# A change to a kernel

A Trainium2 kernel in raw Bass. Each change is traced through the code before it is run; then its result is given, and at the end why.

## The inputs

From the reference program:

~~~python
D_MODEL = 1024
BATCH = 1
SEQ = 256
DEPTH = 2
GDN_HEADS = 8
GDN_DK = 128
GDN_DV = 128
GDN_QK = GDN_HEADS * GDN_DK
GDN_WIDTH = GDN_HEADS * GDN_DV
GDN_CONV_CH = 2 * GDN_QK + GDN_WIDTH
CONV_WIDTH = 5
CHUNK = 64
DIFF_HEADS = 8
DIFF_DH = 64
DIFF_DV = 2 * DIFF_DH
DIFF_QK = DIFF_HEADS * 2 * DIFF_DH
DIFF_WIDTH = DIFF_HEADS * DIFF_DV
Q_BLOCK = 128
ROPE_THETA = 500000.0
ROPE_DIM = DIFF_DH // 4
EPS = 1e-6
_SEG = (GDN_QK, GDN_QK, GDN_WIDTH, 4 * GDN_HEADS, GDN_WIDTH,
        DIFF_QK, DIFF_QK, DIFF_WIDTH, DIFF_WIDTH, D_MODEL, D_MODEL)
N_IN = sum(_SEG)
SPLIT_IDX = tuple(sum(_SEG[:i + 1]) for i in range(len(_SEG) - 1))
DEPTH_2 = 1
MIX_WIDTH = D_MODEL
POOL_WIDTH = MIX_WIDTH // 2
POOL_WINDOWS = (2, 4, 8, 16)
N_POOL_GROUPS = len(POOL_WINDOWS)
POOL_GROUP_DIM = POOL_WIDTH // N_POOL_GROUPS
ATTN_WIDTH = MIX_WIDTH - POOL_WIDTH
HEAD_DIM = 64
N_ATTN_HEADS = ATTN_WIDTH // HEAD_DIM
DILATED_BRANCHES = ((128, 1), (512, 4), (2048, 16))
ATTN_BLOCK = 128
def setup_inputs(seed=0):
    out = dict(first_inputs(seed))
    for name, value in second_inputs(seed + 1).items():
        if name != "x":
            out[name + "_2"] = value
    return out
def setup_inputs(seed=0):
    import zlib
    import numpy as np
    out = dict(_drawn_inputs(seed))
    spreads = {}
    factors = {'diff_subln_w': 3.834,
     'b_router_2': 2.678,
     'b_gate_up_2': 8.0,
     'b_down_2': 8.0,
     'g_ple_2': 7.592}
    for name, (base, spread) in spreads.items():
        noise = np.random.default_rng([zlib.crc32(name.encode()), seed]).standard_normal(out[name].shape)
        drawn = base * np.exp(spread * noise) if base else spread * noise
        out[name] = __import__('jax').numpy.asarray(drawn.astype(out[name].dtype))
    for name, factor in factors.items():
        out[name] = (out[name] * factor).astype(out[name].dtype)
    return out
~~~

## The kernel

This version passes the check below. Parts that the changes do not touch are left out, as marked.

~~~python
import math
from contextlib import ExitStack
import numpy as np
import concourse.bass as bass
from concourse import mybir
F32 = mybir.dt.float32
I32 = mybir.dt.int32
ALU = mybir.AluOpType
ACT = mybir.ActivationFunctionType
AXX = mybir.AxisListType.X
P = 128
S = 256
NT = S // P
D = 1024
KC = D // P
DEPTH = 2
H = 8
PAIRS = 4
NB = 512
CH = 3 * D
CB = CH // P
TAPS = 5
# ... lines 23 to 32 left out
NE = 32
# ... lines 34 to 43 left out
DIFF_SCALE = 64 ** -0.5
C_ID, C_TRI, C_STRICT, C_IOTA, C_LVL = 0, 128, 384, 512, 640
C_M16 = C_LVL + (TOP - 1) * 2 * P
C_BLK = C_M16 + 2 * P
C_ID16 = C_BLK + HALF
C_MISC = C_ID16 + BASE
C_N = C_MISC + 14
V_NORM, V_MIX, V_FFN, V_PLE, V_FIN, V_POOL, V_N = 0, 16, 24, 32, 40, 48, 52
# ... lines 52 to 58 stand in the diff
    i = np.arange(P)[None, :]
    c = np.zeros((P, C_N), np.float32)
    c[:, C_ID:C_ID + P] = j == i
    c[:, C_TRI:C_TRI + P] = j <= i
    c[:, C_TRI + P:C_TRI + 2 * P] = j >= i
    c[:, C_STRICT:C_STRICT + P] = j < i
    c[:, C_IOTA:C_IOTA + P] = i % CAP
    for n in range(TOP - 1):
# ... lines 67 to 102 left out
def block_kernel(nc, a, out):
    ctx = ExitStack()
    with ctx:
        def sb(name, shape, dt=F32):
            return ctx.enter_context(nc.sbuf_tensor(name, shape, dt))
        sems = {}
        def s(name):
            if name not in sems:
# ... lines 111 to 118 stand in the diff
            return next(s(name) for name, signals in ONCE.items() if signal in signals)
        def await_once(eng, signal):
            for name, signals in ONCE.items():
                if signal in signals:
                    eng.wait_ge(s(name), signals.index(signal) + 1)
        class Steps:
            def __init__(self, eng, name):
                self.eng, self.sem, self.base, self.n = eng, s(name), 0, 0
# ... lines 127 to 133 left out
            def link(self, ins):
                self.do(ins)
                self.fence()
# ... lines 137 to 155 left out
        ident = c_main[:, C_ID:C_ID + P]
# ... lines 157 to 194 left out
        def view(at, n):
            return region[:, at:at + n]
# ... lines 197 to 270 left out
        ptok = view(2048, 512).rearrange("p (t c) -> p t c", t=NT)
        pT = view(2560, 512).rearrange("p (k t) -> p k t", k=2)
# ... lines 273 to 283 left out
            return view(at, NT * NE).rearrange("p (t e) -> p t e", t=NT)
        logits, m_gt, m_eq, msk, gates, pre0, pre1, ranks = (te(8128 + 64 * n) for n in range(8))
        top8 = view(8640, 16).rearrange("p (t e) -> p t e", t=NT)
        rt = view(8656, 16)
        gatesT = view(8672, 256)
        rkx = view(8928, 320).rearrange("p (t e) -> p t e", t=NT)
        gx = view(9248, 320).rearrange("p (t e) -> p t e", t=NT)
        rkx_f, gx_f = view(8928, 320), view(9248, 320)
        brow = view(7808, 32)
# ... lines 293 to 298 stand in the diff
        grow_l = view(16768, 1024)
        pb = [ctx.enter_context(nc.psum_tensor(f"bank{n}", [P, NB], F32)) for n in range(8)]
        block = ctx.enter_context(nc.Block())
        LAYER_TILES, seen = [], [0] * SLOTS
        for pos in range(26):
            slot = pos % LAYER_SLOTS
            LAYER_TILES.append((slot, seen[slot]))
            seen[slot] += 1
# ... lines 307 to 334 left out
        lay = "(k p) n -> p k n"
        @block.sync
        def _(sp):
            def load(dst, src, name, **kw):
                sp.dma_start(dst, src, **kw).then_inc(s(name), 16)
            load(c_main[:, C_ID:C_TRI], a["c_main"][:, C_ID:C_TRI], "vec_in")
            load(wk(0)[V_NORM:V_MIX, 0:P], a["norm_w"].rearrange("l (k p) -> (l k) p", p=P), "vec_in")
            for t in range(NT):
                load(x[:, t, :], a["x"][0, t * P:(t + 1) * P, :], "x_in")
            for l in range(DEPTH):
                load(wk(0)[0:TAPS * CB, (1 + l) * P:(2 + l) * P], a["conv_w"][l].rearrange("w (b p) -> (w b) p", p=P), "x_in")
            def gain_rows():
                for row, name in ((V_MIX, "g_mix_2"), (V_FFN, "g_ffn_2"), (V_PLE, "g_ple_2"), (V_FIN, "final_norm_w")):
                    src = a[name] if name != "final_norm_w" else a[name].rearrange("(l n) -> l n", l=1)
                    load(gains[row - V_MIX:row - V_MIX + 8, :], src.rearrange("l (k p) -> (l k) p", p=P), "const_in")
                load(gains[V_POOL - V_MIX:V_N - V_MIX, :], a["pool_scale_2"].rearrange("l (k p) -> (l k) p", p=P), "const_in")
            def wab_in(l, name):
                load(wab[:, l * 256:(l + 1) * 256].rearrange("p (k n) -> p k n", k=KC),
                     a["w_in"][l, :, AB:AB + 4 * H].rearrange(lay, p=P), name)
            read = {}
            def load_tile(dst, src, slot, reader):
                if slot in read:
                    sp.wait_ge(s(read[slot][0]), read[slot][1])
                load(dst, src, f"w_in_slot{slot}")
                read[slot] = reader
            for l in range(DEPTH):
                for pos in range(26):
                    slot = LAYER_TILES[pos][0]
                    load_tile(slot_w(slot), tile_src(l, pos).rearrange(lay, p=P), slot, tile_read(l, pos))
                    if l == 0 and pos == 0:
                        wab_in(0, "wab_in")
                    if l == 0 and pos == 1:
                        load(c_main[:, C_TRI:C_MISC], a["c_main"][:, C_TRI:C_MISC], "const_in")
                        load(rel[0:32, :], a["rel_bias_2"], "const_in")
                        load(bucket, a["c_bucket"], "const_in")
                        gain_rows()
                        wab_in(1, "const_in")
                    if pos == 5:
                        sp.wait_ge(s("gpT_sb"), l + 1)
                        load(rows_scratch, gpT, "rows_stored")
                        sp.wait_ge(s("rows_stored"), 16 * (l + 1))
                        for rows_of, dst, name in ((0, E_all, "g_rows_in"), (4 * H, LT_all, "b_rows_in")):
                            load(dst.rearrange("p h u c -> p (h u c)"),
                                 rows_scratch[rows_of:rows_of + 4 * H, :].rearrange("(o r) c -> o (r c)", o=1).broadcast_to([P, 4 * H * P]), name)
                    if l == 0 and pos == 6:
                        sp.wait_ge(s("bias_rows"), H)
                        for h0, h1 in ((0, 5), (5, H)):
                            load(scratch[h0:h1].rearrange("h p n -> p h n"),
                                 wk(bias_at[h0], h1 - h0).rearrange("p (h n) -> p h n", n=NB), "bias_stored")
            sp.wait_ge(s("z_gated"), 8 * DEPTH)
            load(grow_l, a["final_norm_w"].rearrange("(o n) -> o n", o=1).broadcast_to([P, D]), "fnorm_in")
            for n in range(4):
                c = (n + 1) % 4 * NB
                load_tile(slot_w(MIX_SLOTS[n]), a["w_in_2"][0, :, c:c + NB].rearrange(lay, p=P), MIX_SLOTS[n], ("z2_ps", 2 * (n + 1)))
            read[5] = ("x_added", 4 * DEPTH)
            for n in range(2):
                load_tile(slot_w(MIX_SLOTS[4 + n]), a["w_out_2"][0, :, n * NB:(n + 1) * NB].rearrange(lay, p=P),
                          MIX_SLOTS[4 + n], ("xm_ps", n + 3))
            sp.wait_ge(s("x_added"), 4 * DEPTH)
            load(band, a["c_band"].rearrange("(t p) (g c) -> p t g c", p=P, g=4), "mix_in")
            load(count.rearrange("p (t c) -> p t c", t=NT), a["c_count"].rearrange("(t p) c -> p t c", p=P), "mix_in")
            load(wpool, a["w_pool_2"][0].rearrange("g p c -> p g c"), "mix_in")
            sp.wait_ge(s("bias_stored"), 32)
            sp.wait_ge(s("x_final"), NT)
            for t in range(NT):
                src = bass.AP(scratch.tensor, 255 - t * P, [[NB - 1, P], [P * NB, H], [1, S]])
                load(bias2.rearrange("p (h t k) -> p h t k", h=H, t=NT)[:, :, t, :], src, "mix_in")
            gate_up_src = a["w_gate_up_2"][0].rearrange("e d n -> (e d) n")
            down_src = a["w_down_2"][0].rearrange("e d n -> (e d) n")
            def expert_tile(T, e):
# ... lines 405 to 407 left out
                else:
                    src = down_src[ds(e * D + (j - 4) * 512, 512), :].rearrange("(p k) n -> p (k n)", k=4)
                load(slot_mem(slot), src, f"w_in_slot{slot}")
            for T in range(4):
                sp.wait_ge(s(read[SEQ[T]][0]), read[SEQ[T]][1])
                expert_tile(T, 0)
            await_once(sp, "pooled")
            load(wr, a["w_router_2"][0].rearrange("(k p) e -> p k e", p=P), "ffn_in")
# ... lines 416 to 423 stand in the diff
            load(one_of, a["c_one_of"], "bias_in")
            for T in range(4, 8):
                expert_tile(T, T // 6)
            for T in range(8, 6 * GROUP):
                sp.wait_ge(s("tile_used"), T + 1)
                expert_tile(T, T // 6)
            sp.wait_ge(s("rounds_known"), 1)
            rounds = sp.value_load(rounds_i[0:1, 0:1], min_val=1, max_val=ROUNDS)
            n_groups = sp.snap(rounds * (NE // GROUP))
            with sp.Fori(1, n_groups) as r:
                e = sp.snap(r % (NE // GROUP))
                for T in range(6 * GROUP):
                    sp.wait_ge(s("tile_used"), r * (6 * GROUP) + (T + 1))
                    expert_tile(T, e * GROUP + T // 6)
            n_items = sp.snap(rounds * NE)
            sp.wait_ge(s("tile_used"), n_items * 6 + 1)
            load(slot_mem(SEQ[0])[:, 0:2048].rearrange("p (k n) -> p k n", k=2), a["w_ple_proj_2"][0].rearrange(lay, p=P), f"w_in_slot{SEQ[0]}")
            for n in range(2):
                sp.wait_ge(s("tile_used"), n_items * 6 + (2 + n))
                load(slot_w(SEQ[1 + n]), a["w_ple_gate_2"][0, :, n * NB:(n + 1) * NB].rearrange(lay, p=P), f"w_in_slot{SEQ[1 + n]}")
            sp.wait_ge(s("y_sb"), n_items)
            load(grow_g, a["g_final_2"].rearrange("(o n) -> o n", o=1).broadcast_to([P, D]), "ple_in")
            for u in range(4):
                t, g = divmod(u, 2)
                sp.wait_ge(s("y_final"), u + 1)
                load(out[0][t * P:(t + 1) * P, g * NB:(g + 1) * NB], x[:, t, g * NB:(g + 1) * NB], "stored")
            sp.wait_ge(s("stored"), 16 * 4)
        @block.tensor
        def _(pe):
# ... lines 453 to 456 left out
            def transpose16(src, n, ready=None, bank=0, between=None):
                for t in range(NT):
                    if ready:
                        pe.wait_ge(s(ready[0]), ready[1] + t * ready[2])
                    for kp in range(4):
                        for kk in range(2):
                            last = pe.transpose(pb[bank + kp][:, (2 * kk + t) * P:(2 * kk + t + 1) * P], src(t, 2 * kp + kk), ident)
                        if t == NT - 1:
                            last.then_inc(s("tr_ps"), 1)
                if between:
                    between()
                pe.wait_ge(s("tr_act"), 2 * (n + 1))
                pe.wait_ge(s("tr_dve"), 2 * (n + 1))
            def product(dst, lhs, w, n_k=KC):
                for k in range(n_k):
                    mm = pe.matmul(dst, lhs(k), w(k), start=(k == 0), stop=(k == n_k - 1))
                return mm
# ... lines 474 to 478 left out
            def blk(ap):
                return lambda t, k: ap[:, t, k * P:(k + 1) * P]
            await_once(pe, "ones_set")
            pe.wait_ge(s("vec_in"), 16 * 2)
            pe.transpose(pb[0][:, 0:V_MIX], wk(0)[0:V_MIX, 0:P], ident[0:V_MIX, 0:V_MIX]).then_inc(once("vec_ps"), 1)
            pe.wait_ge(s("x_in"), 16 * (NT + DEPTH))
            for l in range(DEPTH):
                last = pe.transpose(pb[1][:, l * P:l * P + TAPS * CB], wk(0)[0:TAPS * CB, (1 + l) * P:(2 + l) * P],
                                    ident[0:TAPS * CB, 0:TAPS * CB])
            last.then_inc(once("taps_ps"), 1)
            for l in range(DEPTH):
                hb = l * H
                transpose16(blk(x), 3 * l, ("x_added", 4 * l - 2, 2) if l > 0 else None, 4 if l == 0 else 0)
# ... lines 492 to 496 left out
                if l == 0:
                    await_once(pe, "taps_sb")
                else:
                    ab_product()
                for u in range(12):
# ... lines 502 to 505 left out
                    for b in range(2):
                        c = (2 * (u % 2) + b) * P
                        mm = product(pb[u % 4][:, b * S:(b + 1) * S], lambda k: w[:, k, c:c + P], lambda k: hT[:, k, :])
                    mm.then_inc(s("qkv_ps"), 1)
                    if u == 0:
# ... lines 511 to 514 left out
                        for t in range(NT):
                            mm = pe.matmul(pb[4][:, t * P:(t + 1) * P], rr_in[:, t, :], ident, start=True, stop=True)
# ... lines 517 to 533 left out
                    elif l == 0 and u == 3:
                        pe.wait_ge(s("const_in"), 16 * 9)
                        pe.transpose(pb[6][:, 0:V_N - V_MIX], gains, ident[0:V_N - V_MIX, 0:V_N - V_MIX]).then_inc(once("gain_ps"), 1)
                    elif u == 4:
                        pe.wait_ge(s("gp_sb"), l + 1)
                        pe.transpose(pb[5][0:64, P:2 * P], gp, ident).then_inc(s("gpT_ps"), 1)
# ... lines 540 to 553 left out
                for u in range(12):
# ... lines 555 to 561 left out
                    mm = product(pb[u % 4][:, :], lambda k: hT[:, k, t * P:(t + 1) * P], lambda k: w[:, k, :])
# ... lines 563 to 633 left out
                def attention_qk(n):
# ... lines 635 to 639 left out
                    for i, src in enumerate((qb, kb)):
                        for t in range(NT):
                            mm = pe.transpose(pb[4][:, (2 * i + t) * P:(2 * i + t + 1) * P], src[:, t, n * P:(n + 1) * P], ident)
                    mm.then_inc(s("at_qkT_ps"), 1)
                def scores(n):
                    pe.wait_ge(s("at_qkT"), hb + n + 1)
                    if hb + n > 0:
                        pe.wait_ge(s("at_y"), hb + n)
# ... lines 648 to 652 left out
                def kv_rows(n):
                    pe.wait_ge(s("at_qkT"), hb + n + 1)
                    for t in range(NT):
                        pe.transpose(pb[4][:, t * P:(t + 1) * P], head_rows(1, n, t), ident)
                        mm = pe.transpose(pb[4][:, (2 + t) * P:(3 + t) * P], head_rows(2, n, t), ident)
                    mm.then_inc(s("gd_kv_ps"), 1)
                def attention_pT(n):
                    pe.wait_ge(s("at_p"), hb + n + 1)
                    pe.wait_ge(s("gd_vb"), 5 * (hb + n + 1))
                    for kt in range(NT):
                        for t in range(NT):
                            mm = pe.transpose(pb[4][:, (kt * 2 + t) * P:(kt * 2 + t + 1) * P], pm[:, 0, t, kt * P:(kt + 1) * P], ident)
# ... lines 665 to 726 left out
                def feature_pair(bank, w, src, j, b):
                    c = (2 * j + b) * P
                    return product(pb[bank][:, b * S:(b + 1) * S], lambda k: w[:, k, c:c + P], lambda k: src[:, k, :])
# ... lines 730 to 740 left out
                pe.wait_ge(s("at_y"), hb + H)
# ... lines 742 to 749 left out
                transpose16(blk(qb), 3 * l + 2)
# ... lines 751 to 776 left out
            transpose16(blk(x), 6, ("x_added", 4 * DEPTH - 2, 2))
# ... lines 778 to 788 left out
            def turned_qk(i):
# ... lines 790 to 793 left out
                for j in range(4):
                    mm = pe.transpose(pb[4][:, j * P:(j + 1) * P], z2[:, 1 + j // 2, j % 2, i * P:(i + 1) * P], ident)
                mm.then_inc(s("at_qkT_ps"), 1)
# ... lines 797 to 806 left out
            def pair_pT(i):
# ... lines 808 to 810 left out
                for m in range(2):
                    for kt in range(NT):
                        for t in range(NT):
                            c = (kt * 2 + t) * P
                            mm = pe.transpose(pb[(7, 0)[m]][:, c:c + P], p2[i % 2][:, m * 512 + t * S + kt * P:m * 512 + t * S + (kt + 1) * P], ident)
                mm.then_inc(s("at_pT_ps"), 1)
            def pair_out(i):
# ... lines 818 to 821 left out
                else:
                    pe.wait_ge(s("at_y"), n)
                for t in range(NT):
                    for m in range(2):
                        mm = product(pb[1][:, t * P + m * 64:t * P + (m + 1) * 64], lambda kt: aT2[:, m * 4 + kt * 2 + t, :],
                                     lambda kt: z2[:, 3, kt, i * P + m * 64:i * P + (m + 1) * 64], NT)
                mm.then_inc(s("at_o_ps"), 1)
            def turned_out(i):
                pe.wait_ge(s("at_y"), DEPTH * H + i + 1)
                pe.wait_ge(s("at_qkT"), DEPTH * H + PAIRS + i)
                for t in range(NT):
                    mm = pe.transpose(pb[4][:, t * P:(t + 1) * P], bout[:, t * 512 + i * P:t * 512 + (i + 1) * P], ident)
                mm.then_inc(s("at_qkT_ps"), 1)
            def pooling():
# ... lines 836 to 838 left out
                for g in range(4):
                    mm = product(pb[2 + g // 2][:, (g % 2) * S:(g % 2 + 1) * S], lambda t: z2[:, 0, t, g * P:(g + 1) * P],
                                 lambda t: band[:, t, g, :], NT)
                mm.then_inc(once("pool_ps"), 1)
            def pool_mixing():
                await_once(pe, "pooled")
# ... lines 845 to 847 left out
                mm.then_inc(once("pmix_ps"), 1)
            def mix_out(u, parts):
                t, g = divmod(u, 2)
                slot = MIX_SLOTS[4 + g]
                if parts[0] == 0:
                    await_once(pe, "pmixed")
                    if t == 0:
                        pe.wait_ge(s(f"w_in_slot{slot}"), 16 * LOADED[slot])
                    else:
                        pe.wait_ge(s("at_max"), DEPTH * H + PAIRS)
                else:
                    pe.wait_ge(s("at_qkT"), DEPTH * H + PAIRS + parts[-1] - 3)
# ... lines 860 to 887 left out
            pair_pT(2)
            turned_out(0)
            mix_out(2, low)
            pair_out(2)
            turned_out(1)
            mix_out(3, low)
            pair_pT(3)
            turned_out(2)
# ... lines 896 to 901 stand in the diff
            for u in range(4):
                mix_out(u, range(7, 8))
            transpose16(blk(x), 7, ("x_mixed", 2, 2))
            pe.wait_ge(s("ffn_in"), 16 * 3)
# ... lines 906 to 911 stand in the diff
            pe.matmul(pb[1][:, NE:2 * NE], ones[:, :], msk[:, 0, :], start=False, stop=True).then_inc(once("rank_ps"), 1)
            pe.matmul(pb[7][:, 0:NE], ones[:, :], msk[:, 0, :], start=True, stop=False)
            pe.matmul(pb[7][:, 0:NE], ones[:, :], msk[:, 1, :], start=False, stop=True).then_inc(once("count_ps"), 1)
            def gather():
                for t in range(NT):
                    for hf in range(2):
                        mm = pe.matmul(pb[3][hf * 64:(hf + 1) * 64, :], P1[:, t, :], x[:, t, hf * NB:(hf + 1) * NB],
                                       start=(t == 0), stop=(t == 1))
                mm.then_inc(s("gather_ps"), 1)
            def turn_gathered():
                for c in range(4):
                    mm = pe.transpose(pb[3][:, c * P:(c + 1) * P], Xs4[:, c // 2, c % 2, :], ident)
                mm.then_inc(s("XT_ps"), 1)
            def combine():
                for hf in range(2):
                    for t in range(NT):
                        mm = pe.matmul(pb[4 + 2 * t + hf][:, :], CT[hf * 64:(hf + 1) * 64, t, :], ysb[hf * 64:(hf + 1) * 64, :],
                                       start=False, stop=False, skip_group_check=True)
# ... lines 930 to 936 stand in the diff
                mm.then_inc(once("gatesT_ps"), 1)
                await_once(pe, "gatesT")
                for t in range(NT):
                    for g in range(2):
                        pe.matmul(pb[4 + 2 * t + g][:, :], gatesT[0:NE, t * P:(t + 1) * P], biases[0:NE, g * NB:(g + 1) * NB],
                                  start=True, stop=False, skip_group_check=True)
            def expert(r, q):
                i = r * GROUP + q
# ... lines 945 to 950 left out
                pe.wait_ge(s("XT_sb"), i + 1)
# ... lines 952 to 979 left out
                for t in range(NT):
                    mm = pe.transpose(pb[2][:, t * P:(t + 1) * P], Pg[:, t, :], ident)
                mm.then_inc(s("CT_ps"), 1)
                pe.wait_ge(s("act"), i + 1)
                for c in range(4):
                    mm = pe.transpose(pb[0][:, c * P:(c + 1) * P], gm4[:, c, :], ident)
# ... lines 986 to 990 left out
                for j in range(2):
                    wj = weights(4 + j).rearrange("p (k n) -> p k n", k=4)
                    for c in range(4):
                        for hf in range(2):
                            mm = pe.matmul(pb[2][hf * 64:(hf + 1) * 64, :], actT[:, c, j, :], wj[:, c, hf * NB:(hf + 1) * NB],
                                           start=(j == 0 and c == 0), stop=(j == 1 and c == 3))
                    mm.then_inc(s("tile_used"), 1)
            pe.wait_ge(s("onehot"), 1)
# ... lines 999 to 1009 stand in the diff
            n_groups = pe.snap(rounds * (NE // GROUP))
            with pe.Fori(1, n_groups) as r:
                for q in range(GROUP):
                    expert(r, q)
            n_items = pe.snap(rounds * NE)
            per_slot = pe.snap(rounds * (6 * NE // 8))
            def ple_weights(n):
                pe.wait_ge(s(f"w_in_slot{SEQ[n]}"), 16 * (LOADED[SEQ[n]] + 1 + per_slot))
            wp = slot_mem(SEQ[0])[:, 0:2048].rearrange("p (k n) -> p k n", k=2)
            def ple_rows(u):
                t, g = divmod(u, 2)
                product(pb[PLE_BANKS[u]][:, :], lambda k: pT[:, k, t * P:(t + 1) * P],
                        lambda k: wp[:, k, g * NB:(g + 1) * NB], 2).then_inc(s("ple_ps"), 1)
            ple_weights(0)
            ple_rows(0)
# ... lines 1025 to 1034 stand in the diff
                if u >= 4:
                    pe.wait_ge(s("ple_low"), u - 3)
                product(pb[4 + u % 4][:, 0:n], lambda k: hT[:, k, t * P:(t + 1) * P],
                        lambda k: slot_w(SEQ[1 + g])[:, k, c:c + n]).then_inc(s("ple_ps"), 1)
        @block.scalar
        def _(act):
            me = Steps(act, "act_steps")
            in_layer = Steps(act, "act_layer_steps")
            in_head = Steps(act, "act_head_steps")
            in_merge = Steps(act, "act_merge_steps")
            def copies16(n, scale, bank=0):
                for j, kp in enumerate((0, 2)):
                    act.wait_ge(s("tr_ps"), 4 * n + kp + 1)
                    for kk in range(2):
                        k = 2 * kp + kk
                        dst, sc = scale(k)
                        last = act.activation(dst, pb[bank + kp][:, kk * S:(kk + 1) * S], ACT.Copy, scale=sc)
                    last.then_inc(s("tr_act"), 1)
# ... lines 1053 to 1073 left out
            await_once(act, "vec_ps")
            act.activation(vec[:, 0:V_MIX], pb[0][:, 0:V_MIX], ACT.Copy).then_inc(once("vec_sb"), 1)
            await_once(act, "taps_ps")
            act.activation(conv_wT[:, 0:TAPS * CB], pb[1][:, 0:TAPS * CB], ACT.Copy)
            act.activation(conv_wT[:, TAPS * CB:2 * TAPS * CB], pb[1][:, P:P + TAPS * CB], ACT.Copy).then_inc(once("taps_sb"), 1)
            await_once(act, "vec_sb")
# ... lines 1080 to 1084 left out
            await_once(act, "ones_set")
            for l in range(DEPTH):
# ... lines 1087 to 1090 left out
                if l == 0:
                    await_once(act, "lam_sums")
                    act.activation(lam_s, lam_s, ACT.Exp).then_inc(once("lam_exp"), 1)
                    await_once(act, "angles")
                    act.activation(cosb[:, :, :], cosb[:, :, :], ACT.Sin)
                    act.activation(sinb[:, :, :], sinb[:, :, :], ACT.Sin).then_inc(once("sincos"), 1)
# ... lines 1097 to 1099 left out
                for t in range(NT):
                    last = act.activation(ab[:, :, t, :], pb[6][:, t * 32:(t + 1) * 32].rearrange("p (c h) -> p c h", c=4),
                                          ACT.Copy, scale=rstd[:, t:t + 1])
                last.then_inc(s("ab_sb"), 1)
# ... lines 1104 to 1126 left out
                def decay_exp(n):
                    for u in range(4):
                        c = n + u * H
                        last = act.activation(E_all[:, n, u, :], E_all[:, n, u, :], ACT.Relu, bias=gcum[:, c:c + 1], scale=-1.0)
                    last.then_inc(s("gd_diff"), 1)
                    act.wait_ge(s("gd_diff"), hb + n + 1)
                    act.activation(E_all[:, n], E_all[:, n], ACT.Exp, scale=-1.0).then_inc(s("gd_ex"), 1)
                for u in range(12):
                    if l == 0 and u in (7, 8):
                        for h in range(4 * (u - 7), 4 * (u - 6)):
                            act.wait_ge(s("bias_ps"), h + 1)
                            act.activation(wk(bias_at[h]), pb[(4, 7)[h % 2]][:, :], ACT.Copy).then_inc(s("bias_rows"), 1)
                    if l == 0 and u == 4:
                        await_once(act, "gain_ps")
                        act.activation(vec[:, V_MIX:V_N], pb[6][:, 0:V_N - V_MIX], ACT.Copy).then_inc(once("gain_sb"), 1)
# ... lines 1142 to 1153 left out
                for u in range(12):
                    act.wait_ge(s("seg_ps"), l * 12 + u + 1)
                    dst = (qb, kb, vb)[u // 4]
                    act.activation(dst[:, u % 2, (u // 2 % 2) * NB:(u // 2 % 2 + 1) * NB], pb[u % 4][:, :], ACT.Copy,
# ... lines 1158 to 1165 left out
                def level_copy(n, q):
                    act.wait_ge(s("gd_v_ps"), (hb + n) * TOP + q + 1)
                    for h in range(2):
                        rows_of = part(h if q < 2 else 1 - h)
                        cols = 2 * P if q == 1 else P
                        last = act.activation(V64_f[rows_of, 0:cols], pb[h][rows_of, 0:cols], ACT.Copy)
                    last.then_inc(s("gd_vcopy"), 1)
                def uw_copies(n):
                    act.wait_ge(s("gd_uw_ps"), hb + n + 1)
                    act.activation(wT, units(pb[7][:, 0:2 * P]), ACT.Copy).then_inc(s("gd_uw_sb"), 1)
                    act.activation(us, units(pb[2][:, :]), ACT.Copy).then_inc(s("gd_uw_sb"), 1)
                def state_copy(n):
                    act.wait_ge(s("gd_s_ps"), hb + n + 1)
                    act.activation(St, units(pb[7][:, 2 * P:4 * P]), ACT.Copy).then_inc(s("gd_s_sb"), 1)
                def query_state(n):
                    act.wait_ge(s("gd_ws_ps"), hb + n + 1)
                    for d in range(2):
                        c = n + (1 + d) * H
                        last = act.activation(qs[:, d, :], pb[2][:, (2 + d) * P:(3 + d) * P], ACT.Copy, scale=eg[:, c:c + 1])
                    last.then_inc(s("gd_qs"), 1)
# ... lines 1186 to 1192 left out
                def attention_squares(n):
                    act.wait_ge(s("at_o_ps"), hb + n + 1)
                    for t in range(NT):
                        last = act.activation(pm[:, 0, t, 0:P], pb[5][:, t * P:(t + 1) * P], ACT.Square, accum_out=st_d[:, t:t + 1])
                    last.then_inc(s("at_ss"), 1)
# ... lines 1198 to 1201 left out
                def attention_qkT(n):
                    act.wait_ge(s("at_qkT_ps"), hb + n + 1)
                    act.activation(qkTh, pb[4][:, :], ACT.Copy).then_inc(s("at_qkT"), 1)
                def attention_exps(n):
                    act.wait_ge(s("at_max"), hb + n + 1)
                    for m in range(2):
                        for t in range(NT):
                            i = 2 * m + t
                            last = act.activation(pm[:, m, t, :], pb[5 + m][:, t * S:(t + 1) * S], ACT.Exp,
                                                  bias=nmx[:, i:i + 1], scale=DIFF_SCALE, accum_out=ssum[:, i:i + 1])
                    last.then_inc(s("at_exp"), 1)
# ... lines 1213 to 1221 left out
                for n in range(H):
# ... lines 1223 to 1243 left out
                    act.activation(aT, units(pb[4][:, :]), ACT.Copy).then_inc(s("at_pT"), 1)
# ... lines 1245 to 1253 left out
                def gate_exps(g, t):
# ... lines 1255 to 1261 left out
                    for m in range(2):
                        last = act.activation(mg[2 * t + m], mg[2 * t + m], ACT.Exp, scale=-1.0)
                    last.then_inc(s("merge_exp"), 1)
# ... lines 1265 to 1274 left out
            await_once(act, "mix_gain")
# ... lines 1276 to 1284 left out
            for t in range(NT):
                act.activation(r12[:, t:t + 1], rstd2[:, t:t + 1], ACT.Copy, scale=rstd[:, t:t + 1]).then_inc(s("r12"), 1)
            act.wait_ge(s("r12"), NT)
            def z2_copy(i):
                act.wait_ge(s("z2_ps"), i + 1)
                act.activation(z2[:, (i // 2 + 1) % 4, 0, :], pb[i % 4][:, :], ACT.Copy, scale=r12[:, 0:1]).then_inc(s("z2_sb_act"), 1)
            def pair_qk(i):
                act.wait_ge(s("at_qkT_ps"), DEPTH * H + i + 1)
                if i > 0:
                    act.wait_ge(s("at_s_ps"), 2 * (DEPTH * H + i))
                act.activation(qkT2, pb[4][:, :], ACT.Copy).then_inc(s("at_qkT"), 1)
            def pair_exps(i):
                act.wait_ge(s("at_max"), DEPTH * H + i + 1)
                for j in range(4):
                    p_j = p2[i % 2][:, j * S:(j + 1) * S]
                    last = act.activation(p_j, p_j, ACT.Exp, bias=nmx[:, j:j + 1])
                last.then_inc(s("at_exp"), 1)
            def pair_aT(i):
# ... lines 1303 to 1305 left out
                for m in range(2):
                    last = act.activation(aT2[:, 4 * m:4 * m + 4, :], units(pb[(7, 0)[m]][:, :]), ACT.Copy)
                last.then_inc(s("at_pT"), 1)
            def pair_oT(i):
                act.wait_ge(s("at_qkT_ps"), DEPTH * H + PAIRS + i + 1)
                act.activation(mixT[:, 4 + i, :], pb[4][:, 0:S], ACT.Copy).then_inc(s("at_qkT"), 1)
# ... lines 1312 to 1320 left out
            await_once(act, "pool_ps")
            act.activation(pooledT[:, 0:NB], pb[2][:, :], ACT.Copy)
            act.activation(pooledT[:, NB:2 * NB], pb[3][:, :], ACT.Copy).then_inc(once("pooled"), 1)
            await_once(act, "pmix_ps")
            for g in range(4):
                last = act.activation(mixT[:, g, :], pb[2 + g // 2][:, (g % 2) * S:(g % 2 + 1) * S], ACT.Copy,
                                      scale=vec[:, V_POOL + g:V_POOL + g + 1])
            last.then_inc(once("pmixed"), 1)
            pair_exps(2)
            pair_aT(1)
            pair_qk(3)
            pair_exps(3)
            pair_aT(2)
            pair_oT(0)
# ... lines 1335 to 1340 stand in the diff
                me.do(act.activation(x_sq[:, t, :], x[:, t, :], ACT.Square, accum_out=ss[:, t:t + 1]))
            mixed_square(0)
            copies16(7, lambda k: (hT[:, k, :], vec[:, V_FFN + k:V_FFN + k + 1]))
            mixed_square(1)
            me.fence()
            ss_rstd(me)
            await_once(act, "top_neg")
            for t in range(NT):
                last = act.activation(gates[:, t, :], logits[:, t, :], ACT.Exp, bias=rt[:, t:t + 1])
            last.then_inc(once("gate_exp"), 1)
            def gathered(n):
# ... lines 1352 to 1360 stand in the diff
            def results(i):
                act.wait_ge(s("tile_used"), i * 6 + (8 + 6))
                act.activation(ysb, pb[2][:, :], ACT.Copy).then_inc(s("y_sb"), 1)
            sigmoids(0)
            gathered(2)
            await_once(act, "gatesT_ps")
            act.activation(gatesT[0:NE, :], pb[2][0:NE, 0:2 * P], ACT.Copy).then_inc(once("gatesT"), 1)
            results(0)
            act.wait_ge(s("rounds_known"), 1)
            rounds = act.value_load(rounds_i[0:1, 0:1], min_val=1, max_val=ROUNDS)
            n_items = act.snap(rounds * NE)
            with act.Fori(1, n_items) as i:
# ... lines 1373 to 1383 left out
            for u, (t, g, c, n) in enumerate(PLE_UNITS):
                p_u = pl[2 * t + g][:, c:c + n]
                act.wait_ge(s("ple_low"), u + 1)
                me.link(act.activation(p_u, p_u, ACT.Exp, scale=-1.0))
                me.link(act.activation(p_u, p_u, ACT.Ln, bias=one1))
                act.activation(p_u, p_u, ACT.Exp, scale=-1.0).then_inc(s("ple_exp"), 1)
# ... lines 1390 to 1393 left out
        def _(dve):
# ... lines 1395 to 1400 left out
            def copies16(n, scale, bank=0):
                for kp in (1, 3):
                    dve.wait_ge(s("tr_ps"), 4 * n + kp + 1)
                    for kk in range(2):
                        dst, sc = scale(2 * kp + kk)
                        src = pb[bank + kp][:, kk * S:(kk + 1) * S]
                        last = dve.tensor_copy(dst, src) if sc is None else dve.tensor_scalar(dst, src, sc, None, ALU.mult)
                    last.then_inc(s("tr_dve"), 1)
# ... lines 1409 to 1417 left out
            dve.tensor_scalar(ones[:, 0:1], ones[:, 0:1], 1.0, None, ALU.mult).then_inc(once("ones_set"), 1)
            await_once(dve, "ones_set")
            await_once(dve, "vec_sb")
            def angle_rows():
# ... lines 1422 to 1437 left out
                dve.tensor_scalar(sinb[:, :, :], sinb[:, :, :], 1.0, None, ALU.mult).then_inc(once("angles"), 1)
            def lambda_sums():
# ... lines 1440 to 1447 left out
                dve.tensor_scalar(lam_s, lam_s, 1.0, None, ALU.mult).then_inc(once("lam_sums"), 1)
            def lambda_ends():
                await_once(dve, "lam_exp")
# ... lines 1451 to 1455 left out
            for l in range(DEPTH):
# ... lines 1457 to 1463 left out
                if l == 0:
# ... lines 1465 to 1467 left out
                    await_once(dve, "sincos")
# ... lines 1469 to 1511 left out
                if l == 0:
                    await_once(dve, "taps_sb")
# ... lines 1514 to 1516 left out
                for u in range(12):
# ... lines 1518 to 1534 left out
                    elif l == 0 and u == 6:
                        await_once(dve, "gain_sb")
                        dve.tensor_tensor(vec[:, V_MIX:V_MIX + KC], vec[:, V_MIX:V_MIX + KC], vec[:, V_FIN:V_FIN + KC], ALU.mult).then_inc(once("mix_gain"), 1)
# ... lines 1538 to 1699 left out
                def attention_y(n):
# ... lines 1701 to 1704 left out
                    ins.then_inc(s("at_y"), 1)
# ... lines 1706 to 1730 left out
                def gate(us, n):
                    dve.wait_ge(s("gd_y"), n)
                    dve.wait_ge(s("z_sb"), n)
                    dve.wait_ge(s("at_y"), n)
# ... lines 1735 to 1810 left out
            await_once(dve, "mix_gain")
# ... lines 1812 to 1834 left out
            def pair_y(i):
# ... lines 1836 to 1845 left out
                ins.then_inc(s("at_y"), 1)
# ... lines 1847 to 1855 left out
            for i in range(PAIRS):
                pair_y(i)
                if i + 2 < PAIRS:
# ... lines 1859 to 1868 left out
            r2 = Steps(dve, "dve_router_steps")
            await_once(dve, "logits_ps")
            dve.wait_ge(s("rstd"), DEPTH + 2)
            for t in range(NT):
                r2.do(dve.scalar_tensor_tensor(logits[:, t, :], pb[0][:, t * NE:(t + 1) * NE], rstd[:, t:t + 1], brow, ALU.mult, ALU.add))
            r2.fence()
            for t in range(NT):
                r2.do(dve.max(top8[:, t, :], logits[:, t, :]))
            r2.fence()
            dve.tensor_scalar(rt[:, 0:2].unsqueeze(2), top8[:, :, 0:1], -1.0, None, ALU.mult).then_inc(once("top_neg"), 1)
            for t in range(NT):
                r2.do(dve.tensor_scalar(m_gt[:, t, :], logits[:, t, :], top8[:, t, 3:4], None, ALU.is_gt))
                r2.do(dve.tensor_scalar(m_eq[:, t, :], logits[:, t, :], top8[:, t, 3:4], None, ALU.is_equal))
            r2.fence()
            r2.link(dve.tensor_reduce(rt[:, 2:4], m_gt, AXX, ALU.add))
            r2.link(dve.tensor_scalar(rt[:, 4:6], rt[:, 2:4], -1.0, float(TOPK), ALU.mult, ALU.add))
            for t in range(NT):
                r2.do(dve.tensor_tensor_scan(pre0[:, t, :], ones[:, 0:NE], m_eq[:, t, :], 0.0, ALU.mult, ALU.add))
            r2.fence()
            for t in range(NT):
                r2.do(dve.scalar_tensor_tensor(msk[:, t, :], pre0[:, t, :], rt[:, 4 + t:5 + t], m_eq[:, t, :], ALU.is_le, ALU.mult))
            r2.fence()
            dve.tensor_tensor(msk, msk, m_gt, ALU.add).then_inc(once("mask_sb"), 1)
            await_once(dve, "mask_sb")
            await_once(dve, "gate_exp")
            r2.link(dve.tensor_tensor(gates, gates, msk, ALU.mult))
            r2.link(dve.tensor_reduce(rt[:, 6:8], gates, AXX, ALU.add))
            r2.link(dve.reciprocal(rt[:, 8:10], rt[:, 6:8]))
            await_once(dve, "rank_ps")
            r2.link(dve.scalar_tensor_tensor(ranks, pb[1][:, 0:2 * NE].rearrange("p (t e) -> p t e", t=NT), 1.0, msk, ALU.add, ALU.mult))
            r2.link(dve.tensor_scalar(rkx[:, :, 0:NE], ranks, -1.0, None, ALU.add))
# ... lines 1900 to 1904 left out
            ins.then_inc(once("gates_sb"), 1)
            dve.wait_ge(s("bias_in"), 16 * 4)
            dve.tensor_scalar(chosen, ones[:, 0:CAP], one_of[:, 0:1], None, ALU.mult).then_inc(s("chosen"), 1)
            await_once(dve, "gates_sb")
            for r in range(ROUNDS + 1):
                if r > 0:
                    r2.do(dve.tensor_scalar(rkx[:, :, r * NE:(r + 1) * NE], ranks, -1.0 - CAP * r, None, ALU.add))
                r2.do(dve.tensor_copy(gx[:, :, r * NE:(r + 1) * NE], gates))
            r2.fence()
            await_once(dve, "count_ps")
            r2.link(dve.tensor_reduce(rt[:, 10:11], pb[7][:, 0:NE], AXX, ALU.max))
            r2.link(dve.tensor_scalar(rt[:, 11:12], rt[:, 10:11], float(CAP), 1.0, ALU.is_gt, ALU.add))
            for r in range(2, ROUNDS):
                r2.link(dve.scalar_tensor_tensor(rt[:, 11:12], rt[:, 10:11], float(CAP * r), rt[:, 11:12], ALU.is_gt, ALU.add))
            dve.tensor_copy(rounds_i[:, :], rt[:, 11:12]).then_inc(s("rounds_known"), 1)
            def turned(n):
                dve.wait_ge(s("XT_ps"), n)
                dve.tensor_tensor(XT, pb[3][:, :].rearrange("p (c h t) -> p c h t", c=4, h=2),
                                  gX.unsqueeze(3).broadcast_to([P, 4, 2, CAP]), ALU.mult).then_inc(s("XT_sb"), 1)
# ... lines 1924 to 1926 left out
            n_items = dve.snap(rounds * NE)
            NX = (ROUNDS + 1) * NE
            with dve.Fori(0, n_items) as i:
# ... lines 1930 to 1952 left out
            dve.wait_ge(s("combined"), n_items)
# ... lines 1954 to 1957 left out
            copies16(8, lambda k: (hT[:, k, :], vec[:, V_PLE + k:V_PLE + k + 1]), 4)
            def gate_low(u):
                t, g, c, n = PLE_UNITS[u]
                dve.wait_ge(s("ple_ps"), 4 + u + 1)
                dve.tensor_scalar(pl[2 * t + g][:, c:c + n], pb[4 + u % 4][:, 0:n], rstd[:, t:t + 1], -40.0, ALU.mult, ALU.max).then_inc(s("ple_low"), 1)
            def last_norm(t):
                dve.wait_ge(s("x_ple"), (2, 5)[t])
                dve.wait_ge(s("rstd"), DEPTH + 4 + t)
                for g in range(2):
                    xs = x[:, t, g * NB:(g + 1) * NB]
                    dve.scalar_tensor_tensor(xs, xs, rstd[:, t:t + 1], grow_g[:, g * NB:(g + 1) * NB], ALU.mult, ALU.mult).then_inc(s("y_final"), 1)
            dve.wait_ge(s("ple_in"), 16 * 2)
            dve.wait_ge(s("rstd"), DEPTH + 3)
            gate_low(0)
            for u, (t, g, c, n) in enumerate(PLE_UNITS):
                if u + 1 < len(PLE_UNITS):
# ... lines 1974 to 1980 stand in the diff
                    last_norm(0)
            last_norm(1)
        @block.gpsimd
        def _(pool):
            for l in range(DEPTH):
                hb = l * H
                pool.wait_ge(s("b_rows_in"), 16 * (l + 1))
                for n in range(H):
# ... lines 1989 to 2014 left out
            pool.wait_ge(s("at_y"), DEPTH * H)
_INS = ["x", "positions", "norm_w", "w_in", "conv_w", "a_log", "dt_bias", "gdn_norm_w", "diff_lambda", "diff_subln_w",
        "w_pa", "w_pb", "w_out", "final_norm_w", "p_2", "g_mix_2", "w_in_2", "w_pool_2", "pool_scale_2", "rel_bias_2",
        "w_out_2", "g_ffn_2", "w_router_2", "b_router_2", "w_gate_up_2", "b_gate_up_2", "w_down_2", "b_down_2",
        "g_ple_2", "w_ple_gate_2", "w_ple_proj_2", "g_final_2"]
# ... lines 2020 to 2031 left out
~~~

## The check

Each version is built for the chip and then run in the instruction-level simulator with its race detector on. The run must end, and the outputs must be finite and agree with the reference within bounds. A version can fail by a data race, a semaphore race, a deadlock, NaN or inf, wrong values, a read of memory that it has not written, or a refusal by the build. The simulator fills memory that was never written with NaN and refuses most reads of bytes that still belong to an earlier tile. The race detector takes semaphore waits and drains, with what follows from them, as order. Queue order serves between TensorE's matmuls and transposes, except in the row-tile case below; on another engine it does not order a compute instruction's write after an earlier compute instruction's read, whatever the distance. It also counts as data races, when nothing orders them, two engines on one PSUM bank and 32-partition quadrant, reads included; two matmuls from different row tiles of one tiling mode into one bank and quadrant; and two Pool instructions in which different Q7 cores both read or both write the same 16 partitions, the cores being counted from each operand's start partition. A wait on an engine's compute instruction covers its earlier compute instructions. Most reads of SBUF or PSUM bytes last written under another tensor's name are refused, padding included.

## Change 1, to the kernel above

~~~diff
--- before.py
+++ after.py
@@ -52,7 +52,7 @@
 GRAM_UNITS = (1, 3, 4, 6)
 GATE_BANKS = ((4, 6), (5, 7))
 MIX_BANKS = (2, 3, 5, 6)
-PLE_BANKS = (0, 1, 3, 2)
+PLE_BANKS = (0, 1)
 PLE_UNITS = ((0, 0, 0, 512), (0, 1, 0, 512), (1, 0, 0, 512), (1, 1, 0, 256), (1, 1, 256, 256))
 def shape_constants():
     j = np.arange(P)[:, None]
@@ -111,8 +111,8 @@
                 sems[name] = ctx.enter_context(nc.semaphore(name))
             return sems[name]
         ONCE = {
-            "pe_once": ("vec_ps", "taps_ps", "gain_ps", "pool_ps", "pmix_ps", "logits_ps", "rank_ps", "count_ps", "pT_ps", "gatesT_ps"),
-            "act_once": ("vec_sb", "taps_sb", "lam_exp", "sincos", "gain_sb", "pooled", "pmixed", "gate_exp", "pT_sb", "gatesT"),
+            "pe_once": ("vec_ps", "taps_ps", "gain_ps", "pool_ps", "pmix_ps", "pT_ps", "logits_ps", "rank_ps", "count_ps", "gatesT_ps"),
+            "act_once": ("vec_sb", "taps_sb", "lam_exp", "sincos", "gain_sb", "pooled", "pmixed", "pT_sb", "gate_exp", "ple_sb", "gatesT"),
             "dve_once": ("ones_set", "lam_sums", "angles", "mix_gain", "top_neg", "mask_sb", "gates_sb"),
         }
         def once(signal):
@@ -293,6 +293,8 @@
         gX_rows = view(7840, KC)
         gX = gX_rows.rearrange("p (h c) -> p c h", h=2)
         biases = view(9600, 1024)
+        wp_early = view(4608, 2048).rearrange("p (k n) -> p k n", k=2)
+        ple_late = [view(10624, NB), view(2048, NB)]
         pl = [view(3072 + n * NB, NB) for n in range(4)]
         xn3 = view(0, 2048).rearrange("p (t c) -> p t c", t=NT)
         grow_g = view(5120, 1024)
@@ -416,8 +418,11 @@
             load(brow, a["b_router_2"].broadcast_to([P, NE]), "ffn_in")
             sp.dma_start(gX_rows.rearrange("p (j k) -> p j k", k=2), a["g_ffn_2"][0].rearrange("(j p k) -> p j k", p=P, k=2),
                          allow_slow_non_contiguous=True).then_inc(s("ffn_in"), 16)
+            sp.wait_ge(s("at_qkT_ps"), DEPTH * H + PAIRS)
+            load(ptok, a["p_2"][0, 0].rearrange("(t p) c -> p t c", p=P), "ple_in")
+            sp.wait_ge(s("at_y"), DEPTH * H + PAIRS)
+            load(wp_early, a["w_ple_proj_2"][0].rearrange(lay, p=P), "wp_in")
             sp.wait_ge(s("x_mixed"), 4)
-            load(ptok, a["p_2"][0, 0].rearrange("(t p) c -> p t c", p=P), "ple_in")
             load(biases[0:NE, :], a["b_down_2"][0], "bias_in")
             for g in range(2):
                 load(biases[NE * (g + 1):NE * (g + 2), :], a["b_gate_up_2"][0, :, g * D:(g + 1) * D], "bias_in")
@@ -896,6 +901,11 @@
             mix_out(0, range(4, 7))
             pair_out(3)
             mix_out(1, range(4, 7))
+            pe.wait_ge(s("ple_in"), 16)
+            for t in range(NT):
+                for k in range(2):
+                    mm = pe.transpose(pb[7][:, k * S + t * P:k * S + (t + 1) * P], ptok[:, t, k * P:(k + 1) * P], ident)
+            mm.then_inc(once("pT_ps"), 1)
             mix_out(2, range(4, 7))
             turned_out(3)
             mix_out(3, range(4, 7))
@@ -906,6 +916,10 @@
             for t in range(NT):
                 mm = narrow(pb[0][:, t * NE:(t + 1) * NE], lambda k: hT[:, k, t * P:(t + 1) * P], lambda k: wr[:, k, :])
             mm.then_inc(once("logits_ps"), 1)
+            await_once(pe, "pT_sb")
+            pe.wait_ge(s("wp_in"), 16)
+            for g in range(2):
+                product(pb[5 + g][:, :], lambda k: pT[:, k, P:2 * P], lambda k: wp_early[:, k, g * NB:(g + 1) * NB], 2).then_inc(s("ple_ps"), 1)
             await_once(pe, "mask_sb")
             pe.matmul(pb[1][:, 0:NE], strict, msk[:, 0, :], start=True, stop=True).then_inc(s("tile_used"), len(SEQ))
             pe.matmul(pb[1][:, NE:2 * NE], strict, msk[:, 1, :], start=True, stop=False)
@@ -930,7 +944,7 @@
                 mm.then_inc(s("combined"), 1)
             def down_biases():
                 await_once(pe, "gates_sb")
-                await_once(pe, "pT_sb")
+                await_once(pe, "ple_sb")
                 pe.wait_ge(s("rounds_known"), 1)
                 for t in range(NT):
                     mm = pe.transpose(pb[2][0:NE, t * P:(t + 1) * P], gates[:, t, :], ident)
@@ -999,11 +1013,6 @@
             gather()
             pe.wait_ge(s("X_sb"), 1)
             turn_gathered()
-            pe.wait_ge(s("ple_in"), 16)
-            for t in range(NT):
-                for k in range(2):
-                    mm = pe.transpose(pb[2][:, k * S + t * P:k * S + (t + 1) * P], ptok[:, t, k * P:(k + 1) * P], ident)
-            mm.then_inc(once("pT_ps"), 1)
             for q in range(GROUP):
                 expert(0, q)
             rounds = pe.value_load(rounds_i[0:1, 0:1], min_val=1, max_val=ROUNDS)
@@ -1025,10 +1034,8 @@
             pe.wait_ge(s("y_sb"), n_items)
             combine()
             ple_rows(1)
-            pe.wait_ge(s("XT_sb"), n_items + 1)
-            ple_rows(2)
             pe.wait_ge(s("x_moe"), 4)
-            transpose16(blk(x), 8, None, 4, lambda: ple_rows(3))
+            transpose16(blk(x), 8, None, 4)
             for u, (t, g, c, n) in enumerate(PLE_UNITS):
                 if u < 2:
                     ple_weights(1 + g)
@@ -1335,6 +1342,8 @@
             pair_oT(1)
             pair_aT(3)
             pair_oT(2)
+            await_once(act, "pT_ps")
+            act.activation(pT, pb[7][:, :].rearrange("p (k t) -> p k t", k=2), ACT.Copy).then_inc(once("pT_sb"), 1)
             pair_oT(3)
             def mixed_square(t):
                 act.wait_ge(s("x_mixed"), 2 * (t + 1))
@@ -1352,9 +1361,11 @@
                 act.wait_ge(s("gather_ps"), n)
                 act.activation(Xs, pb[3][:, :], ACT.Copy).then_inc(s("X_sb"), 1)
             act.preload_act_table_set("sigmoid_and_others")
+            act.wait_ge(s("ple_ps"), 2)
+            for g in range(2):
+                last = act.activation(ple_late[g], pb[5 + g][:, :], ACT.Copy)
+            last.then_inc(once("ple_sb"), 1)
             gathered(1)
-            await_once(act, "pT_ps")
-            act.activation(pT, pb[2][:, :].rearrange("p (k t) -> p k t", k=2), ACT.Copy).then_inc(once("pT_sb"), 1)
             def sigmoids(i):
                 act.wait_ge(s("g_clamped"), i + 1)
                 act.activation(sg, gm, ACT.Sigmoid, scale=1.702).then_inc(s("sig"), 1)
@@ -1974,7 +1985,7 @@
                     gate_low(u + 1)
                 p_u = pl[2 * t + g][:, c:c + n]
                 dve.wait_ge(s("ple_exp"), u + 1)
-                r2.link(dve.tensor_tensor(p_u, p_u, pb[PLE_BANKS[2 * t + g]][:, c:c + n], ALU.mult))
+                r2.link(dve.tensor_tensor(p_u, p_u, (pb[PLE_BANKS[g]] if t == 0 else ple_late[g])[:, c:c + n], ALU.mult))
                 xs = x[:, t, g * NB + c:g * NB + c + n]
                 dve.tensor_tensor(xs, xs, p_u, ALU.add).then_inc(s("x_ple"), 1)
                 if u == 2:
~~~

### Trace

1. The hunks in order.
- `PLE_BANKS` shrinks from four banks to (0, 1).
- `ONCE`: `pT_ps` moves before `logits_ps`, `pT_sb` moves before `gate_exp`, and `ple_sb` is new after `gate_exp`.
- New views: `wp_early` at region columns 4608 to 6656, `ple_late` at 10624 to 11136 and at 2048 to 2560.
- SP: the `ptok` load moves up behind `at_qkT_ps`; a new load of `wp_early` stands behind `at_y` and signals `wp_in`.
- PE: the `ptok` transposes move into pb[7], between two mix parts.
- PE: two early products go to pb[5] and pb[6] after the logits.
- `down_biases` waits for `ple_sb`; the old transposes into pb[2] go.
- PE tail: `ple_rows(2)`, `ple_rows(3)` and the `XT_sb` wait go.
- ACT: the `pT` copy moves before `pair_oT(3)`; `ple_late` copies come before `gathered(1)`.
- DVE: the last multiply reads `ple_late` for t = 1.

2. Do the once-counters match issue order? PE issues `pool_ps`, `pmix_ps`, then the new transposes with `pT_ps`, then `logits_ps`, `rank_ps`, `count_ps`, and `gatesT_ps` inside `down_biases`. The tuple has that order. ACT issues `pooled`, `pmixed`, `pT_sb`, then `gate_exp`, then `ple_sb`, then `gatesT`. That matches too. `once` and `await_once` both use names, so each shifted value follows.

3. Can the PE wait `pe.wait_ge(s("ple_in"), 16)` hang? SP must pass `at_qkT_ps` >= 16 + 4 = 20. The layers give 16 and `turned_qk(0..3)` four more. `turned_out` uses the same semaphore, but PE issues `turned_qk(3)` before `turned_out(0)`, so the twentieth increment is `turned_qk(3)`, already issued. SP does not wait for `at_y` 20 until after it has issued the `ptok` load. No cycle arises from these two waits.

4. SP has earlier waits: `pooled`, and `sp.wait_ge(s(read[SEQ[T]][0]), read[SEQ[T]][1])` for T = 0..3. `pooled` precedes `pair_exps(2)` on ACT and is harmless. For the mix tiles, `read` is ("z2_ps", 2(n+1)) for the first four and ("xm_ps", n + 3) for the two output-weight tiles. If SEQ[0..3] held an output-weight slot, SP would need `xm_ps` 3 while PE stands before the last mix parts. `SEQ` and `MIX_SLOTS` are left out. The tiles T = 4..7 carry no individual read wait and stand behind `x_mixed` >= 4, which is the arrangement suited to the output-weight slots. Nothing printed shows the bad case; this stays a residual risk.

5. ACT against PE around the new copy: ACT does `pair_oT(2)`, awaits `pT_ps`, copies, then does `pair_oT(3)`. PE's `mix_out(1, range(4, 7))` needs `at_qkT` >= 20 + 6 - 3 = 23, which `pair_oT(0..2)` provides. PE then transposes and only later issues `turned_out(3)`. No cycle.

6. Bank 7: `pair_pT(3)` writes pb[7] and pb[0], and `pair_aT(3)` reads them before signalling `at_pT`. `pair_out(3)` consumes `aT2`; its wait on `at_pT` is in left-out lines, but it belongs to that read. The new transposes follow it on PE. They fill columns k*256 + t*128, so all 512, and ACT reads all 512. The next PE writer of pb[7] is the count matmul, after `await_once(pe, "pT_sb")`. `transpose16(..., 7)` uses banks 0 to 3. The bank is ordered.

7. Banks 5 and 6 are in `MIX_BANKS`. The new products come after `transpose16(blk(x), 7, ("x_mixed", 2, 2))`, which waits for 2 and then 4, so DVE has read all mix sums. ACT copies after `ple_ps` >= 2. The next printed writers are the start=True matmuls in `down_biases`, behind `ple_sb`. That wait also replaces `pT_sb`; pb[2] no longer holds `pT`, and its earlier `transpose16` contents were released by `tr_act` and `tr_dve`.

8. `ple_ps` counts: two early products make 2, `ple_rows(0)` and `ple_rows(1)` make 4, and the gate products continue from 5. `gate_low(u)` waits for 4 + u + 1, still right. ACT's wait for 2 can only be met by the early pair. `divmod(u, 2)` gives t = 0 for u = 0, 1, so banks 0 and 1 hold token half 0. The early lhs `pT[:, k, P:2 * P]` is half 1, g selects the same columns, and the two-step contraction is unchanged. DVE picks pb for t = 0 and `ple_late[g]` for t = 1, with the same c:c+n slices. Values agree.

9. Did the removed `XT_sb` wait guard anything left? `PLE_BANKS[2]` was pb[3], which DVE's `turned` reads. The tail now writes no pb[3]; `transpose16` 8 uses banks 4 to 7, and `ple_rows(3)` in pb[2] is gone too. The wait goes with its access. `between` defaults to None in effect.

10. `ptok` and `ple_late[1]` share columns 2048 to 2560. ACT writes `ple_late[1]` after `ple_ps` 2; PE's reads of `ptok` completed before `pT_ps`. The Trainium skill's TensorE page states that matmuls start and complete in program order, and ACT waited for `pT_ps` as well. `ple_in` also orders the DMA. `grow_g`, at 5120 to 6144, overlaps `wp_early`, but loads after `y_sb` >= n_items. `pl[3]`, 4608 to 5120, is written after the experts. `wp_early` reads finish before `rank_ps`, so DVE work after that wait is ordered behind them.

11. Who held 2048 to 3072 and 4608 to 6656 when the new loads start? The placements of `z2`, `bout`, `mixT`, `p2` and `x_sq` are left out. The chosen waits fit dead q/k data (all `turned_qk` done) and dead v, probability or bias data (all `pair_y` done). A `bout` or `mixT` inside `wp_early` would be a race, since `turned_out(3)` still reads `bout` after `at_y` 20. Likewise an `x_sq` there, or one across `pT`, would collide. Column 10624 starts directly where `biases` ends; whether an expert buffer lies there is left out. No printed view collides.

12. Operand rules: `wp_early` and `pT` are SBUF operands, outputs of PE are PSUM, ACT reads PSUM and writes SBUF. The DVE multiply has both SBUF inputs on partition 0, the same quadrant. The skill's DMA page requires the full 16 before data is used; PE waits for 16 on `wp_in`, a semaphore with one DMA. `grow_g` adds the second 16 to `ple_in` only after PE's later work, so the wait for 16 means `ptok`.

13. `ple_late` reaches DVE in order: ACT's later `ple_exp` increment, on which DVE waits, covers the earlier copies. The `await_once(pe, "pT_sb")` and `wp_in` waits precede `mask_sb`; neither depends on the router, so nothing circular appears.

14. Weighing: no printed line fails. The riskiest new access is the early DMA into `wp_early`, closed as to its readers by `wp_in` and as to earlier users by `sp.wait_ge(s("at_y"), DEPTH * H + PAIRS)`, as far as the visible layout goes. Remaining risk is a hidden overlap, then the slot wait of step 4. The forecast is a pass.

Verdict before the run: it passes the check (chance of passing: 76 in 100).

### Result

The version passed the check. It also gave the right result on a Trainium2 chip.

## Why change 1 passed

A near version failed with a semaphore race:

~~~text
SemaphoreRace: SP (I-217) increments semaphore 130:ple_in from 16 to 32 and is not ordered after PE (I-4380)'s wait for it >= 16, which can be met by SP (I-215) (incremented it to 16) and also by this update: on hardware the wait may pass after either.
~~~

From that version to this one:

~~~diff
--- before.py
+++ after.py
@@ -422,5 +422,5 @@
             load(ptok, a["p_2"][0, 0].rearrange("(t p) c -> p t c", p=P), "ple_in")
             sp.wait_ge(s("at_y"), DEPTH * H + PAIRS)
-            load(wp_early, a["w_ple_proj_2"][0].rearrange(lay, p=P), "ple_in")
+            load(wp_early, a["w_ple_proj_2"][0].rearrange(lay, p=P), "wp_in")
             sp.wait_ge(s("x_mixed"), 4)
             load(biases[0:NE, :], a["b_down_2"][0], "bias_in")
@@ -918,5 +918,5 @@
             mm.then_inc(once("logits_ps"), 1)
             await_once(pe, "pT_sb")
-            pe.wait_ge(s("ple_in"), 32)
+            pe.wait_ge(s("wp_in"), 16)
             for g in range(2):
                 product(pb[5 + g][:, :], lambda k: pT[:, k, P:2 * P], lambda k: wp_early[:, k, g * NB:(g + 1) * NB], 2).then_inc(s("ple_ps"), 1)
@@ -1978,5 +1978,5 @@
                     xs = x[:, t, g * NB:(g + 1) * NB]
                     dve.scalar_tensor_tensor(xs, xs, rstd[:, t:t + 1], grow_g[:, g * NB:(g + 1) * NB], ALU.mult, ALU.mult).then_inc(s("y_final"), 1)
-            dve.wait_ge(s("ple_in"), 16 * 3)
+            dve.wait_ge(s("ple_in"), 16 * 2)
             dve.wait_ge(s("rstd"), DEPTH + 3)
             gate_low(0)
~~~

The new early loads share a narrow stretch of the SP queue, and the easiest break is the completion count that PE trusts. PE runs `pe.wait_ge(s("ple_in"), 16)` before turning `ptok`. That wait is sound only if every other increment of `ple_in` is ordered after the wait or after the increments that it counts.

The near version loaded `wp_early` on `ple_in` too, behind only `sp.wait_ge(s("at_y"), DEPTH * H + PAIRS)`. That count follows `pair_out(3)`, which PE issues before its `ple_in` wait, so it does not show that the wait has passed, nor that the `ptok` load has landed. The message states it: SP I-217 raises `ple_in` from 16 to 32, unordered after PE I-4380's wait for 16, which I-215 was to meet. I-215 is likely the `ptok` load and I-217 the `wp_early` load.

Here `wp_early` signals `wp_in`, and PE waits for that with `pe.wait_ge(s("wp_in"), 16)`. The second `ple_in` load is `grow_g`, behind `sp.wait_ge(s("y_sb"), n_items)`, long after PE's wait.

The deciding rule is the message's. The Trainium skill's DMA page gives the chip's reason: two DMAs in flight on one semaphore can fill a count before the first has fully landed. This version also gave the right result on a chip; the near version's chip behaviour is not run.

The trace in hindsight. The forecast was right. Step 12 decided it: `grow_g` adds the second 16 to `ple_in` only after PE's later work, and `wp_in` has one DMA. It did not name `y_sb`, the wait that holds `grow_g` back, though step 10 had. Recounted: `ple_ps` 2 + 2 = 4, then `gate_low(0)` waits for 5; `at_qkT` 16 + 4 + 3 = 23; `biases` ends at 9600 + 1024 = 10624. Steps 4 and 11 rested on left-out lines (`SEQ`, `MIX_SLOTS`, the placement of `z2`, `bout`, `mixT`, `p2`, `x_sq`), and step 7 on unseen writers. The pass settles their doubts about hang and overlap for this program in the simulator; the chip run shows only a right result.

To carry over. When a load is moved early or added beside another, check for each semaphore and each wait for a lower count that the engine's earlier waits do not already show met that every later increment is ordered after the wait or after the increments that it counts; if it is ordered after neither, one cure is to give the DMA its own semaphore or a wait that gives that order.
